# A change to a kernel

A Trainium2 kernel in Tile. Each change is traced through the code before it is run; then its result is given, and at the end why.

## The inputs

From the reference program:

~~~python
D_MODEL = 1024
BATCH = 1
SEQ = 2048
DEPTH = 1
CTX_LEN = 256
GRID_W = 64
CHUNK = 64
N_DIR = 2
GLA_HEADS = 4
GLA_DK = 64
GLA_DV = 128
GLA_RANK = 16
GLA_TAU = 16.0
GLA_QK = GLA_HEADS * GLA_DK
GLA_V = GLA_HEADS * GLA_DV
GDN_HEADS = 4
GDN_DK = 128
GDN_DV = 128
GDN_QK = GDN_HEADS * GDN_DK
GDN_V = GDN_HEADS * GDN_DV
CONV_K = 3
CONV_CH = 2 * GDN_QK + GDN_V
EPS = 1e-6
SPLIT_SIZES = (GLA_QK, GLA_QK, GLA_V, GLA_V, N_DIR * GLA_RANK,
               GDN_QK, GDN_QK, GDN_V, GDN_V, N_DIR * GDN_HEADS, N_DIR * GDN_HEADS,
               2 * D_MODEL)
D_IN = sum(SPLIT_SIZES)
kernel_name = 'hybrid_gla_gdn_prefix_dit_block'
_drawn_inputs = setup_inputs
def setup_inputs(seed: int = 0) -> dict:
    key = jax.random.key(seed)
    ks = jax.random.split(key, 24)
    def nrm(k, shape, scale):
        return jax.random.normal(k, shape, jnp.float32) * scale
    dt = jnp.exp(jax.random.uniform(ks[13], (DEPTH, N_DIR, GDN_HEADS), jnp.float32, np.log(1e-3), np.log(1e-1)))
    return {
        'x': nrm(ks[0], (BATCH, SEQ, D_MODEL), 1.0),
        'c': nrm(ks[1], (BATCH, D_MODEL), 1.0),
        'ctx': nrm(ks[2], (BATCH, CTX_LEN, D_MODEL), 1.0),
        'c_ctx': nrm(ks[3], (D_MODEL,), 1.0),
        'w_mod': nrm(ks[4], (DEPTH, D_MODEL, 3 * D_MODEL), 0.5 * D_MODEL ** -0.5),
        'b_mod': nrm(ks[5], (DEPTH, 3 * D_MODEL), 0.02),
        'norm_g': 1.0 + nrm(ks[6], (DEPTH, D_MODEL), 0.05),
        'w_in': nrm(ks[7], (DEPTH, D_MODEL, D_IN), D_MODEL ** -0.5),
        'gla_up': nrm(ks[8], (DEPTH, N_DIR, GLA_RANK, GLA_QK), GLA_RANK ** -0.5),
        'gla_ub': nrm(ks[9], (DEPTH, N_DIR, GLA_QK), 0.1),
        'gla_onorm': 1.0 + nrm(ks[10], (DEPTH, GLA_DV), 0.05),
        'gdn_conv': nrm(ks[11], (DEPTH, CONV_K, CONV_K, CONV_CH), 1.0 / CONV_K),
        'gdn_a_log': jnp.log(jax.random.uniform(ks[12], (DEPTH, N_DIR, GDN_HEADS), jnp.float32, 1.0, 16.0)),
        'gdn_dt_bias': dt + jnp.log(-jnp.expm1(-dt)),
        'gdn_onorm': 1.0 + nrm(ks[14], (DEPTH, GDN_DV), 0.05),
        'w_gla_out': nrm(ks[15], (DEPTH, GLA_V, D_MODEL), GLA_V ** -0.5),
        'w_gdn_out': nrm(ks[16], (DEPTH, GDN_V, D_MODEL), GDN_V ** -0.5),
        'b_gate': nrm(ks[17], (DEPTH, 2 * D_MODEL), 0.1),
        'w_o': nrm(ks[18], (DEPTH, D_MODEL, D_MODEL), D_MODEL ** -0.5),
        'final_g': 1.0 + nrm(ks[19], (D_MODEL,), 0.05),
    }
def setup_inputs(seed=0):
    import zlib
    import numpy as np
    out = dict(_drawn_inputs(seed))
    spreads = {}
    factors = {'ctx': 8.0,
     'c_ctx': 8.0,
     'b_mod': 4.245,
     'norm_g': 4.161,
     'gla_up': 2.947,
     'gla_ub': 8.0,
     'gla_onorm': 8.0,
     'gdn_a_log': 3.315,
     'gdn_onorm': 8.0,
     'b_gate': 8.0}
    for name, (base, spread) in spreads.items():
        noise = np.random.default_rng([zlib.crc32(name.encode()), seed]).standard_normal(out[name].shape)
        drawn = base * np.exp(spread * noise) if base else spread * noise
        out[name] = __import__('jax').numpy.asarray(drawn.astype(out[name].dtype))
    for name, factor in factors.items():
        out[name] = (out[name] * factor).astype(out[name].dtype)
    return out
~~~

## The kernel

This version passes the check below. Parts that the changes do not touch are left out, as marked.

~~~python
import itertools
import math
from contextlib import ExitStack
import numpy as np
import concourse.bass as bass
import concourse.tile as tile
from concourse import mybir
from concourse._compat import with_exitstack
F32 = mybir.dt.float32
F32R = mybir.dt.float32r
F16 = mybir.dt.float16
BF16 = mybir.dt.bfloat16
# ... lines 13 to 16 left out
PSUM = bass.MemoryType.PSUM
DRAM = bass.MemoryType.DRAM
P = 128
D = 1024
KD = D // P
CTX = 256
SEQ = 2048
T = CTX + SEQ
NCH = T // P
NLAT = SEQ // P
NCTX = CTX // P
EPS = 1e-6
GW = 64
GH = SEQ // GW
C_AQ, C_AK, C_AV, C_AG, C_ALR = 0, 256, 512, 1024, 1536
C_BQ, C_BK, C_BV, C_BG, C_BB, C_MG = 1568, 2080, 2592, 3104, 3616, 3632
LEVELS = (64, 32, 16, 8, 4, 2, 1)
# ... lines 34 to 77 left out
class Build:
    def __init__(self, ctx, tc, io, out, dbg=None):
        self.ctx, self.tc, self.nc, self.io, self.out = ctx, tc, tc.nc, io, out
        self.dbg = dbg or {}
    def pool(self, name, bufs=1, space=None, ctx=None, side=None):
        kw = {} if space is None else {"space": space}
        if side is not None:
            kw["side"] = side
        return (ctx or self.ctx).enter_context(self.tc.tile_pool(name=name, bufs=bufs, **kw))
    def consts(self):
        nc, io = self.nc, self.io
        cp = self.pool("const")
        self.cp = cp
        self.kf = cp.tile([P, 5 * P], F32, name="kf")
        nc.sync.dma_start(self.kf, io["kf"][:, 0:5 * P])
        self.ident = self.kf[:, K_ID:K_ID + P]
# ... lines 94 to 102 left out
    def split(self, dst_hi, dst_lo, src, hi="scalar", lo="gpsimd"):
        nc = self.nc
        if hi == "scalar":
            nc.scalar.copy(dst_hi, src)
        else:
            nc.vector.tensor_copy(dst_hi, src)
        getattr(nc, lo).tensor_tensor(dst_lo, src, dst_hi.bitcast(F32), op=ALU.subtract)
    def act_set(self, name):
        self.tc.keep_in_program_order(self.nc.scalar.preload_act_table_set(name))
# ... lines 112 to 117 left out
        nc.scalar.activation(r, b, AF.Exp, scale=-0.5)
# ... lines 119 to 123 left out
    def phase_mod(self, xload):
        nc, io = self.nc, self.io
        cp = self.cp
        rows = 8 + 8 + 24 + 8 + 16 + 2
# ... lines 128 to 133 left out
        with ExitStack() as ctx:
            tp = self.pool("mod", 1, ctx=ctx)
            wp = self.pool("modw", 3, ctx=ctx)
# ... lines 137 to 145 left out
            ct = tp.tile([108, P], F32, name="ct")
# ... lines 147 to 176 left out
    def x_tile(self, c):
        nc, io = self.nc, self.io
        x = self.xp.tile([P, D], F32, name="x")
        src = io["ctx"][0, c * P:(c + 1) * P, :] if c < NCTX else io["x"][0, (c - NCTX) * P:(c - NCTX + 1) * P, :]
# ... lines 181 to 184 left out
    def phase_front(self, ctx, actx):
        nc, io = self.nc, self.io
        hp = self.pool("hT", 1, ctx=ctx)
        hc = self.pool("hTc", 1, ctx=actx, side="right")
        tiles = [(2 + 4 * i, 4, 0) for i in range(4)] + [(0, 2, 1)]
        self.hT = []
        for (c0, n, which) in tiles:
            pool = hc if which else hp
            self.hT.append((c0 * P, n * P, pool.tile([P, KD, n * P], F32R, name=f"hi{c0}"),
# ... lines 194 to 200 left out
        self.wz = self.pool("wz", 2, ctx=ctx)
        self.zs = self.pool("zs", 3, ctx=ctx)
        self.wr = self.pool("wr", 2, ctx=actx)
        self.pz = self.pool("pz", 5, PSUM, ctx=actx)
        pp = self.pool("hp", 3, PSUM, ctx=rctx)
        for ti, (c0, n, which) in enumerate(tiles):
            _, _, hi, lo = self.hT[ti]
            for hf in range(n // 2):
# ... lines 209 to 214 left out
                for k2 in range(KD // 2):
                    pt = pp.tile([P, 2, 256], F32, name="pt")
                    ht = self.hs.tile([P, 2, 256], F32, name="hf")
# ... lines 218 to 223 left out
                    ks = slice(2 * k2, 2 * k2 + 2)
# ... lines 225 to 230 left out
    def raw_w(self, cols):
        nc, io = self.nc, self.io
        wv = io["w_in"].rearrange("o (k p) n -> p (o k) n", p=P)
        raw = self.wr.tile([P, KD, P], F32, name="w")
        if sum(n for _, _, n in cols) < P:
            nc.gpsimd.memset(raw, 0.0)
        for (dst, src, n) in cols:
            nc.sync.dma_start(raw[:, :, dst:dst + n], wv[:, :, src:src + n])
        return raw
    def split_w(self, raw):
        hi = self.wz.tile([P, KD, P], F32R, name="wh")
        lo = self.wz.tile([P, KD, P], F32R, name="wl")
        self.split(hi, lo, raw)
        return hi, lo
    def proj(self, w, consume, tiles=None, lag=0):
        nc = self.nc
        hi, lo = w
# ... lines 248 to 278 left out
    def gates_dense(self, groups):
        nc = self.nc
        w = self.load_w(self.gate_cols(groups[0]))
        for i, g in enumerate(groups):
            eat = self.gate_eat(g)
            raw = self.raw_w(self.gate_cols(groups[i + 1])) if i + 1 < len(groups) else None
# ... lines 285 to 308 left out
    def av_group(self, j):
        nc = self.nc
        w = self.load_w([(0, C_AV + j * P, P)])
        def consume(t0, n, ps):
# ... lines 313 to 315 left out
            for i in range(n // P):
                nc.tensor.transpose(pt[:, i * P:(i + 1) * P], ob[:, i * P:(i + 1) * P], self.ident)
# ... lines 318 to 322 left out
    def small_group(self):
        nc, io, cp = self.nc, self.io, self.cp
        with ExitStack() as ctx:
            sp = self.pool("sms", 2, ctx=ctx, side="right")
            w = self.load_w([(0, C_ALR, 32), (64, C_BB, 16)])
            up = sp.tile([33, 2, 256], F32, name="up", bufs=1)
            nc.vector.memset(up, 0.0)
# ... lines 330 to 336 stand in the diff
                nc.gpsimd.memset(t, 1.0)
            def small(t0, n, ps):
                sm = sms[(t0 // 512) % 2]
                nc.scalar.copy(sm[0:32, 0:n], ps[0:32, 0:n])
                nc.scalar.copy(sm[64:80, 0:n], ps[64:80, 0:n])
                for i in range(n // P):
                    c = t0 // P + i
                    pb = self.pq.tile([P, 512], F32, name="pq")
                    nc.tensor.transpose(pb[:, 0:P], sm[:, i * P:(i + 1) * P], self.ident)
                    nc.vector.tensor_copy(bd[:, c, :], pb[:, 64:80])
# ... lines 347 to 364 left out
    def conv_group(self, which, j):
        nc, sp = self.nc, self.cs
# ... lines 367 to 396 left out
        for tap in range(3):
            wcol = self.cw[:, (3 + tap) * 12 + ch:(3 + tap) * 12 + ch + 1]
            src = zcx[:, tap:tap + CTX]
            if tap == 0:
                nc.vector.tensor_scalar(acx, src, wcol, None, op0=ALU.mult)
            else:
                nc.vector.scalar_tensor_tensor(acx, src, wcol, acx, op0=ALU.mult, op1=ALU.add)
        posts.append((acx, 0, CTX))
        R = GH // 2
        for hf in range(2):
            acc = sp.tile([P, R, GW], F32, name="acc", bufs=2)
            for tap in range(9):
                dy, dx = tap // 3, tap % 3
                wcol = self.cw[:, tap * 12 + ch:tap * 12 + ch + 1]
                src = zpad[:, hf * R + dy:hf * R + dy + R, dx:dx + GW]
                if tap == 0:
                    nc.vector.tensor_scalar(acc, src, wcol, None, op0=ALU.mult)
                else:
# ... lines 415 to 434 stand in the diff
            cs = slice((j // 4) * 512, (j // 4) * 512 + 512)
            if j % 4 == 0:
                pg = self.pq.tile([P, 512], F32, name="pq")
                br = self.cs.tile([1, 512], F32, name="sq")
                nc.sync.dma_start(br, self.io["b_mod"][:, 2 * D + cs.start:2 * D + cs.stop])
            w = self.wr.tile([P, KD, P], F32, name="w")
            nc.sync.dma_start(w, self.wm[:, :, 2 * D + j * P:2 * D + (j + 1) * P])
            o = (j % 4) * P
            for kk in range(KD):
                nc.tensor.matmul(pg[0:1, o:o + P], self.sc[:, 0, kk:kk + 1], w[:, kk, :], start=(kk == 0), stop=(kk == KD - 1))
            if j % 4 == 3:
                nc.vector.tensor_tensor(br, pg[0:1, :], br, op=ALU.add)
                nc.vector.tensor_scalar(br, br, 0.5, None, op0=ALU.mult)
                nc.sync.dma_start(self.d_gt[:, cs], br)
    def phase_proj(self):
        nc = self.nc
        with ExitStack() as ctx:
            dp = self.dp
            self.d_qkv = [dp.tile([P, 3, 4, P], F32, name=f"dqkv{c}") for c in range(NCH)]
            self.d_aqk = [dp.tile([P, 2, 2, P], F32, name=f"daqk{c}") for c in range(NCH)]
            self.d_av = [dp.tile([P, 512], F32, name=f"dav{c}") for c in range(NCH)]
            self.d_gd = [[dp.tile([P, 3, 4, P], F32, name=f"dgd{d}_{c}") for c in range(NCH)] for d in range(2)]
# ... lines 457 to 463 stand in the diff
            self.pq = self.pool("pq", 3, PSUM, ctx=actx)
            self.small_group()
            self.cs = self.pool("cs", 2, ctx=actx, side="right")
            self.zpad = self.cs.tile([P, GH + 2, GW + 2], F32, name="zpad", bufs=1)
# ... lines 468 to 474 stand in the diff
                for j in range(4):
                    post = self.conv_group(which, j)
# ... lines 477 to 491 stand in the diff
            self.ppe = self.pool("pbe", 2, PSUM, ctx=bctx)
            self.ppl = self.pool("pbl", 3, PSUM, ctx=bctx)
            self.wr = self.pool("wrb", 1, ctx=bctx)
            self.gdn_consts(self.pool("gdc", 1, ctx=bctx))
            self.wk = self.pool("gdw", 2, ctx=bctx)
            self.act_set("exp_and_others")
            dense = self.gates_dense([g for g in range(24) if not 8 <= g < 12])
            order = [0, 1] + [c for s in range(NLAT // 2) for c in (2 + s, NCH - 1 - s)]
            total = 20 * 4 * 6
            done, cur = 0, None
            for i in range(NCH + 1):
                gens = []
                if cur is not None:
                    gens += [(self.gdn_solve(d, cur[0], cur[1][d]), 16) for d in range(2)]
# ... lines 506 to 512 stand in the diff
                self.weave(gens)
                cur = nxt
            for _ in dense:
                pass
    def scalars(self, bd, sp, pq):
        nc, io, cp = self.nc, self.io, self.cp
        ad = cp.tile([P, 2, 8], F32, name="ad")
        nc.sync.dma_start(ad[:, 0, :], io["gdn_a_log"].rearrange("o d h -> o (d h)").broadcast_to([P, 8]))
        nc.sync.dma_start(ad[:, 1, :], io["gdn_dt_bias"].rearrange("o d h -> o (d h)").broadcast_to([P, 8]))
        nc.scalar.activation(ad[:, 0, :], ad[:, 0, :], AF.Exp)
        N8 = [P, NCH, 8]
        sc = lambda nm, dt=F32: cp.tile(N8, dt, name=nm)
        self.beta, self.negeg, self.ek, self.egl = sc("beta"), sc("negeg"), sc("ek"), sc("egl")
# ... lines 526 to 533 left out
        nc.scalar.activation(e, bb, AF.Exp, scale=-1.0)
# ... lines 535 to 539 left out
        nc.scalar.activation(e, e, AF.Exp, scale=-1.0)
# ... lines 541 to 553 left out
        self.split(self.ghi, self.glo, g, hi="vector", lo="vector")
# ... lines 555 to 572 left out
    def mask_tiles(self, mp):
        nc, io = self.nc, self.io
        self.ki = mp.tile([P, 2, len(MASK_LEVELS), 64], I32, name="kit")
        nc.sync.dma_start(self.ki.rearrange("p d l t -> p (d l t)"), io["ki"])
        self.mk = {}
        for i, m in enumerate(MASK_LEVELS):
            for d in range(2):
                self.mk[d, m] = self.ki[:, d, i, :]
    def gdn_consts(self, mp):
        nc, io = self.nc, self.io
        self.mask_tiles(mp)
        self.m01 = mp.tile([P, 2, P], F32R, name="m01")
        self.neg = mp.tile([P, 2, P], BF16, name="neg")
# ... lines 586 to 591 stand in the diff
            nc.sync.dma_start(w.rearrange("p a b -> p (a b)"), io["kf"][:, K_NEG:K_N])
            nc.vector.tensor_copy(self.neg, w[:, 0:4:2, :])
        nc.vector.tensor_copy(self.m01[:, 0], self.kf[:, K_GT:K_GT + P])
        nc.vector.tensor_copy(self.m01[:, 1], self.kf[:, K_LT:K_LT + P])
        nc.vector.tensor_copy(self.idb, self.ident)
        nc.vector.tensor_copy(self.id16, self.ident.unsqueeze(1).broadcast_to([P, 4, P]))
        nc.vector.tensor_scalar(self.nid16, self.ident, -1.0, None, op0=ALU.mult)
    def gla_consts(self, mp):
# ... lines 600 to 620 stand in the diff
    def heads(ap):
        return ap.rearrange("p (h t) -> p h t", h=4)
    @staticmethod
    def flat(ap):
# ... lines 625 to 628 left out
    def pred(self, out, mask, data, m):
        B = [P, 4, 64 // m, m]
        mv = mask.rearrange("p (j i) -> p j i", i=m).unsqueeze(1).broadcast_to(B)
        self.nc.vector.copy_predicated(out, mv, data)
    def blockput(self, dst, src, d, m):
        nc = self.nc
# ... lines 635 to 641 stand in the diff
        return t[:, c, 4 * d:4 * d + 4].unsqueeze(2).broadcast_to([P, 4, P])
    def gdn_front(self, c, rs):
        nc, wk = self.nc, self.wk
        B4 = [P, 4, P]
        full = lambda ap: ap.unsqueeze(1).broadcast_to(B4)
        qk = wk.tile([P, 2, 4, P], F32, name="gqk", bufs=1)
# ... lines 648 to 655 stand in the diff
            rr = []
            for g in (self.ghi, self.glo):
                t = wk.tile(B4, F32R, name="R")
                nc.gpsimd.tensor_tensor(t, self.bc(g, c, d).bitcast(F32), full(m_r), op=ALU.mult)
                rr.append(t)
            n = wk.tile(B4, F32, name="n32", bufs=3)
            nc.gpsimd.tensor_tensor(n, self.bc(self.negb, c, d), full(st), op=ALU.mult)
            yield
# ... lines 664 to 666 left out
            nc.tensor.matmul(self.heads(ps), self.idb, full(self.neg[:, d]), start=False, stop=True)
            t = wk.tile(B4, F32, name="dec")
# ... lines 669 to 694 left out
        for d in range(2):
            kt = wk.tile(B4, F32, name="tm")
# ... lines 697 to 706 left out
    def gdn_solve(self, d, c, r):
        nc, wk = self.nc, self.wk
        B4 = [P, 4, P]
# ... lines 710 to 715 left out
        ps = self.pl()
# ... lines 717 to 722 left out
        for m in (2, 4, 8, 16, 32, 64):
# ... lines 724 to 731 left out
            pw = ps[:, 256:512].rearrange("p (h t) -> p h t", h=4)
# ... lines 733 to 739 left out
        ps = self.pl()
        pf = self.heads(ps)
        nc.tensor.matmul(ps, self.nid16, self.flat(U), start=True, stop=False)
# ... lines 743 to 749 left out
        ps = self.pl()
# ... lines 751 to 755 left out
        ps = self.pl()
# ... lines 757 to 765 left out
    def gdn_load(self, d, c, r):
        nc, kp = self.nc, self.kp
        r["d"], r["c"] = d, c
        need_o = c >= NCTX
        a = 0 if need_o else 1
        qk = kp.tile([P, 2, 4, P], F32, name="qk", bufs=4)
# ... lines 772 to 778 left out
    def gdn_scan(self, r, need_o):
        nc, wk = self.nc, self.wk
        d, c = r["d"], r["c"]
        S = self.Sb[d]
        B4 = [P, 4, P]
        col = lambda t, h: t[:, c, 4 * d + h:4 * d + h + 1]
# ... lines 785 to 795 left out
        if need_o:
            l = c - NCTX
            prev = self.prev_o(1, l)
            po = self.heads(self.pv())
            for h in range(4):
                nc.tensor.matmul(po[:, h], r["qT"][:, h, :], S[:, h], start=True, stop=True)
            oi = self.op.tile(B4, F32, name="oi", bufs=4)
            for h in range(4):
                if prev is None:
                    nc.scalar.mul(oi[:, h], po[:, h], col(self.eg, h))
                else:
                    nc.vector.scalar_tensor_tensor(oi[:, h], po[:, h], col(self.eg, h), prev[:, h], op0=ALU.mult, op1=ALU.add)
            yield
        ps = self.heads(self.pv())
        for h in range(4):
            nc.tensor.matmul(ps[:, h], r["ub"][:, h], rhs[:, h], start=True, stop=True)
# ... lines 812 to 826 stand in the diff
            po = self.heads(self.pv())
            for h in range(4):
                nc.tensor.matmul(po[:, h], r["at"][:, h], vn[:, h], start=True, stop=True)
            nc.vector.tensor_tensor(oi, po, oi, op=ALU.add)
# ... lines 831 to 842 stand in the diff
        nc.sync.dma_start(g, self.d_g[c][:, d, :])
        gh = wk.tile([P, 256], F32R, name="gh")
        gl = wk.tile([P, 256], F32R, name="gl")
# ... lines 846 to 918 stand in the diff
        S = self.Sa[d]
        ps = self.pv()
        for h in range(4):
            ct, hp = h // 2, h % 2
            nc.tensor.matmul(ps[64 * hp:64 * hp + 64, ct * P:(ct + 1) * P], r["kt"][:, 64 * h:64 * h + 64],
                             r["v"][:, h * P:(h + 1) * P], start=True, stop=True)
        S2 = self.st.tile([P, 2, P], F32, name=f"Sa{d}")
        for ct in range(2):
            pc = ps[:, ct * P:(ct + 1) * P]
            if S is None:
                nc.vector.tensor_copy(S2[:, ct], pc)
            else:
                nc.vector.scalar_tensor_tensor(S2[:, ct], S[:, ct], r["dec"][:, ct:ct + 1], pc, op0=ALU.mult, op1=ALU.add)
        self.Sa[d] = S2
        yield
# ... lines 934 to 949 stand in the diff
        if l not in self.seen[i]:
            return None
        t = self.op.tile([P, 4, P], F32, name="prev")
        self.nc.sync.dma_start(t.rearrange("p h t -> p (h t)"), self.d_o[i][l])
        return t
    def put_o(self, i, l, o):
# ... lines 956 to 958 left out
        else:
            yield from self.finish(i, l, o)
    def finish(self, mi, l, src):
        nc, wk = self.nc, self.wk
# ... lines 963 to 971 left out
        nc.scalar.activation(ss, ss, AF.Exp, scale=-0.5)
        nc.gpsimd.tensor_tensor(src, src, ss.unsqueeze(2).broadcast_to([P, 4, P]), op=ALU.mult)
# ... lines 974 to 981 left out
        nc.sync.dma_start(self.d_y[l // 2, :, mi * 4:mi * 4 + 4, (l % 2) * P:(l % 2) * P + P], y)
        yield
    @staticmethod
    def weave(gens):
        live = [[0.0, 1.0 / n, i, g] for i, (g, n) in enumerate(gens)]
        while live:
            x = min(live, key=lambda e: (e[0] + e[1], e[2]))
            try:
                next(x[3])
                x[0] += x[1]
            except StopIteration:
                live.remove(x)
# ... lines 994 to 1006 stand in the diff
            self.op = self.pool("op", 2, ctx=ctx)
# ... lines 1008 to 1016 stand in the diff
            prev = None
            for si in range(len(order) + 1):
                gens = []
                if prev is not None:
                    for (a, b, need) in prev:
                        gens.append((self.gdn_scan(b, need), 12))
                        gens.append((self.gla_scan(a, need), 8))
                cur = []
                if si < len(order):
                    for d in range(2):
                        c = order[si][d]
# ... lines 1028 to 1062 stand in the diff
                    ps = pp.tile([P, 512], F32, name="pm")
                    for half in range(2):
                        i = 0
                        for k in range(4 * half, 4 * half + 4):
                            for (wi, yy) in ((0, yh), (0, yl), (1, yh)):
                                nc.tensor.matmul(ps[:, half * 256:half * 256 + 256], wab[wi][:, k, j * P:(j + 1) * P],
                                                 yy[:, k, :], start=(i == 0), stop=(i == 11))
                                i += 1
                    t = sp.tile([P, 2, 256], F32, name="mt")
                    nc.vector.scalar_tensor_tensor(t, ga, 1.0, ps.rearrange("p (a t) -> p a t", a=2), op0=ALU.add, op1=ALU.mult)
                    m = sp.tile([P, 256], F32, name="mm")
                    nc.gpsimd.tensor_tensor(m, t[:, 0], t[:, 1], op=ALU.add)
                    self.split(mh[:, j], ml[:, j], m)
                for i in range(2):
# ... lines 1077 to 1080 left out
                    for n in range(2):
                        ps = pp.tile([P, 512], F32, name="po")
# ... lines 1083 to 1088 left out
                        cs = slice(n * 512, (n + 1) * 512)
# ... lines 1090 to 1099 left out
def tile_layer(ctx, tc, io, out, dbg=None, stop=99):
    b = Build(ctx, tc, io, out, dbg)
    b.consts()
    b.dp = b.pool("dram", 1, DRAM)
# ... lines 1104 to 1113 left out
def kernel(**inputs):
# ... lines 1115 to 1120 left out
    io = {n[3:]: nc.dram_tensor(n, a.shape, mybir.dt.from_np(a.dtype), kind="ExternalInput").ap() for n, a in arrays.items()}
# ... lines 1122 to 1126 left out
~~~

## The check

Each version is built for the chip and then run in the instruction-level simulator with its race detector on. The run must end, and the outputs must be finite and agree with the reference within bounds. A version can fail by a data race, a semaphore race, a deadlock, NaN or inf, wrong values, a read of memory that it has not written, or a refusal by the build. The simulator fills memory that was never written with NaN and refuses most reads of bytes that still belong to an earlier tile. Tile gives a tile its slot at its first write; tiles of one tag take their slots in the order in which the code first writes them, while other ready work may be reordered; a deadlock over slots is found when the kernel is built. The race detector takes semaphore waits and drains, with what follows from them, as order. Queue order serves between TensorE's matmuls and transposes, except in the row-tile case below; on another engine it does not order a compute instruction's write after an earlier compute instruction's read, whatever the distance. It also counts as data races, when nothing orders them, two engines on one PSUM bank and 32-partition quadrant, reads included; two matmuls from different row tiles of one tiling mode into one bank and quadrant; and two Pool instructions in which different Q7 cores both read or both write the same 16 partitions, the cores being counted from each operand's start partition. A wait on an engine's compute instruction covers its earlier compute instructions. Most reads of SBUF or PSUM bytes last written under another tensor's name are refused, padding included.

## Change 1, to the kernel above

~~~diff
--- before.py
+++ after.py
@@ -330,7 +330,7 @@
             for d in range(2):
                 nc.sync.dma_start(up[16 * d:16 * d + 16, d, :], io["gla_up"][0, d])
                 nc.sync.dma_start(up[32:33, d, :], io["gla_ub"][0, d:d + 1, :])
-            bd = cp.tile([P, NCH, 16], F32, name="bd")
+            bd = sp.tile([P, NCH, 16], F32, name="bd", bufs=1)
             self.act_set("natural_log_exp_and_others")
             sms = [sp.tile([P, 512], F32, name=f"sm{i}", bufs=1) for i in range(2)]
             for t in sms:
@@ -415,20 +415,6 @@
                     nc.vector.scalar_tensor_tensor(acc, src, wcol, acc, op0=ALU.mult, op1=ALU.add)
             posts.append((acc.rearrange("p r w -> p (r w)"), CTX + hf * R * GW, R * GW))
         return lambda: [post(*p) for p in posts]
-    def out_split(self, j):
-        nc, io = self.nc, self.io
-        raw = self.wr.tile([P, KD, P], F32, name="w")
-        cols = slice((j % 8) * P, (j % 8) * P + P)
-        if j < 8:
-            for i, n in enumerate(("w_gla_out", "w_gdn_out")):
-                nc.sync.dma_start(raw[:, 4 * i:4 * i + 4, :], io[n][0, :, cols].rearrange("(k p) n -> p k n", p=P))
-        else:
-            nc.sync.dma_start(raw, io["w_o"][0, :, cols].rearrange("(k p) n -> p k n", p=P))
-        hi = self.wz.tile([P, KD, P], F32R, name="wh")
-        lo = self.wz.tile([P, KD, P], F32R, name="wl")
-        self.split(hi, lo, raw)
-        nc.sync.dma_start(self.d_ow[j // 8][0][:, :, cols], hi.bitcast(F32))
-        nc.sync.dma_start(self.d_ow[j // 8][1][:, :, cols], lo.bitcast(F32))
     def gt_row(self):
         nc = self.nc
         for j in range(8):
@@ -457,7 +443,6 @@
             self.d_vt = [dp.tile([P, 4, P], F32, name=f"dvt{c}") for c in range(NCH)]
             self.d_g = [dp.tile([P, 2, 256], F32, name=f"dg{c}") for c in range(NCH)]
             self.d_gate = dp.tile([SEQ // 256, P, 24, 256], F32, name="dgate")
-            self.d_ow = [[dp.tile([P, KD, D], F32, name=f"dow{i}{k}") for k in range(2)] for i in range(2)]
             self.d_gt = dp.tile([1, D], F32, name="dgt")
             actx = ctx.enter_context(ExitStack())
             self.phase_front(ctx, actx)
@@ -468,7 +453,6 @@
             self.zcx = self.cs.tile([P, CTX + 2], F32, name="zcx", bufs=1)
             nc.gpsimd.memset(self.zpad, 0.0)
             nc.gpsimd.memset(self.zcx, 0.0)
-            side = [lambda j=j: self.out_split(j) for j in range(16)]
             fill = [lambda: self.gla_group(1, 1)] + [lambda j=j: self.av_group(j) for j in range(4)]
             n = 0
             for which in range(3):
@@ -477,15 +461,10 @@
                     fl = fill.pop(0)() if fill and n % 2 == 0 else None
                     if n == 0:
                         self.gt_row()
-                    else:
-                        side.pop(0)()
                     post()
                     if fl:
                         fl()
-                        side.pop(0)()
                     n += 1
-            while side:
-                side.pop(0)()
             actx.close()
             bctx = ctx.enter_context(ExitStack())
             self.pz = self.pool("pzb", 3, PSUM, ctx=bctx)
@@ -506,7 +485,7 @@
                 nxt = None
                 if i < NCH:
                     nxt = (order[i], ({}, {}))
-                    gens.append((self.gdn_front(nxt[0], nxt[1]), 9))
+                    gens.append((self.gdn_front(nxt[0], nxt[1]), 10))
                 want = total * (i + 1) // (NCH + 1)
                 gens.append((itertools.islice(dense, want - done), want - done))
                 done = want
@@ -586,6 +565,11 @@
         self.idb = mp.tile([P, P], BF16, name="idb")
         self.id16 = mp.tile([P, 4, P], F16, name="id16")
         self.nid16 = mp.tile([P, P], F16, name="nid16")
+        self.bones = mp.tile([P, 2], F32, name="bones")
+        nc.vector.memset(self.bones, 0.0)
+        nc.vector.memset(self.bones[0:64, 0:1], 1.0)
+        nc.vector.memset(self.bones[64:128, 1:2], 1.0)
+        self.diag = self.cp.tile([P, NLAT, 4], F32, name="diag")
         with ExitStack() as ctx:
             sp = self.pool("mcs", 1, ctx=ctx)
             w = sp.tile([P, 4, P], F32, name="kn")
@@ -600,21 +584,20 @@
         nc, io = self.nc, self.io
         self.mask_tiles(mp)
         self.wt = mp.tile([P, 2, 9, P], F32R, name="wt")
-        self.bones = mp.tile([P, 2], F32, name="bones")
         with ExitStack() as ctx:
             sp = self.pool("mcs", 1, ctx=ctx)
             w = sp.tile([P, K_NEG - K_W], F32, name="kw")
             nc.sync.dma_start(w, io["kf"][:, K_W:K_NEG])
             nc.vector.tensor_copy(self.wt.rearrange("p a b c -> p (a b c)"), w)
-        nc.vector.memset(self.bones, 0.0)
-        nc.vector.memset(self.bones[0:64, 0:1], 1.0)
-        nc.vector.memset(self.bones[64:128, 1:2], 1.0)
+        self.atb = [mp.tile([P, 4, P], F32, name=f"atb{i}") for i in range(3)]
+        for t in self.atb:
+            nc.gpsimd.memset(t, 0.0)
     def pe(self):
         return self.ppe.tile([P, 512], F32, name="pe")
     def pl(self):
         return self.ppl.tile([P, 512], F32, name="pl")
     def pg(self):
-        return self.ppg.tile([P, 512], F32, name="pg")
+        return self.ppg.tile([P, 2, 2, P], F32, name="pg")
     def pv(self):
         return self.ppv.tile([P, 512], F32, name="pv")
     @staticmethod
@@ -635,7 +618,7 @@
         if m == 64:
             rows = slice(0, 64) if d == 0 else slice(64, 128)
             cols = slice(64, 128) if d == 0 else slice(0, 64)
-            nc.vector.tensor_copy(dst[rows, :, cols], src[rows])
+            nc.scalar.copy(dst[rows, :, cols], src[rows])
         else:
             self.pred(self.later(dst, d, m), self.mk[d, m], src.rearrange("p h (j i) -> p h j i", i=m), m)
     def bc(self, t, c, d):
@@ -648,8 +631,18 @@
         nc.sync.dma_start(qk, self.d_qkv[c][:, 0:2])
         vc = wk.tile(B4, F32, name="gv", bufs=1)
         nc.sync.dma_start(vc, self.d_qkv[c][:, 2])
+        if c >= NCTX:
+            a = wk.tile(B4, F32R, name="R").bitcast(F32)
+            nc.sync.dma_start(a, self.d_aqk[c].rearrange("p a b t -> p (a b) t"))
         kq = qk.rearrange("p a h t -> p h a t")
         dec, n32 = [], []
+        if c >= NCTX:
+            nc.gpsimd.tensor_tensor(a[:, 0:2], a[:, 0:2], a[:, 2:4], op=ALU.mult)
+            pd = self.pe()
+            for ct in range(2):
+                nc.tensor.matmul(pd[:, 2 * ct:2 * ct + 2], a[:, ct], self.bones, start=True, stop=True)
+            nc.vector.tensor_scalar(self.diag[:, c - NCTX, :], pd[:, 0:4], 2.0, None, op0=ALU.mult)
+            yield
         for d in range(2):
             m_r = self.kf[:, (K_LE, K_GE)[d]:(K_LE, K_GE)[d] + P]
             st = self.kf[:, (K_LT, K_GT)[d]:(K_LT, K_GT)[d] + P]
@@ -812,15 +805,16 @@
         vn = wk.tile(B4, F32, name="vn")
         nc.vector.tensor_tensor(vn, ps, self.bc(self.beta, c, d), op=ALU.mult)
         yield
+        S2 = self.st.tile(B4, F32, name=f"Sb{d}")
+        if S is not None:
+            nc.gpsimd.tensor_tensor(S2, S, self.bc(self.egl, c, d), op=ALU.mult)
         ps = self.heads(self.pv())
         for h in range(4):
             nc.tensor.matmul(ps[:, h], r["kt"][:, h], vn[:, h], start=True, stop=True)
-        S2 = self.st.tile(B4, F32, name=f"Sb{d}")
-        for h in range(4):
-            if S is None:
-                nc.vector.tensor_copy(S2[:, h], ps[:, h])
-            else:
-                nc.vector.scalar_tensor_tensor(S2[:, h], S[:, h], col(self.egl, h), ps[:, h], op0=ALU.mult, op1=ALU.add)
+        if S is None:
+            nc.vector.tensor_copy(S2, ps)
+        else:
+            nc.vector.tensor_tensor(S2, S2, ps, op=ALU.add)
         self.Sb[d] = S2
         yield
         if need_o:
@@ -831,12 +825,12 @@
             yield
             yield from self.put_o(1, l, oi)
     def gla_prep(self, d, c, r):
-        nc, wk, kp = self.nc, self.wk, self.kp
+        nc, wk, kp = self.nc, self.gw, self.kp
         r["d"], r["c"] = d, c
         need_o = c >= NCTX
-        qk = kp.tile([P, 2, 2, P], F32, name="aqk", bufs=2)
+        qk = wk.tile([P, 2, 2, P], F32, name="aqk")
         nc.sync.dma_start(qk.rearrange("p a b t -> p (a b t)"), self.d_aqk[c].rearrange("p a b t -> p (a b t)"))
-        v = kp.tile([P, 512], F32, name="av", bufs=3)
+        v = kp.tile([P, 512], F32, name="av", bufs=4)
         nc.sync.dma_start(v, self.d_av[c])
         r["v"] = v
         g = wk.tile([P, 256], F32, name="g")
@@ -846,73 +840,65 @@
         self.split(gh, gl, g)
         yield
         last = P - 1 if d == 0 else 0
-        dec = kp.tile([P, 2], F32, name="dec", bufs=3)
+        dec = kp.tile([P, 2], F32, name="dec", bufs=4)
         ke = wk.tile([P, 2, P], F32, name="ke")
-        qe = self.qez[d][c % 2]
-        ql = self.qz[d]
         q, k = qk[:, 0], qk[:, 1]
-        kls = []
-        if need_o:
-            qkp = wk.tile([P, 2, P], F32, name="qkp")
-            nc.gpsimd.tensor_tensor(qkp, q, k, op=ALU.mult)
-        for ct in range(2):
-            E = wk.tile([P, 9, P], F32, name="E")
-            for b in range(3):
+        E = wk.tile([P, 9, 2, P], F32, name="E")
+        for b in range(3 if need_o else 1):
+            n = 3 if need_o else 2
+            for ct in range(2):
                 ps = self.pe()
-                w = self.wt[:, d, 3 * b:3 * b + 3, :].rearrange("p a t -> p (a t)")
-                nc.tensor.matmul(ps[:, 0:384], gh[:, ct * P:(ct + 1) * P], w, start=True, stop=False)
-                nc.tensor.matmul(ps[:, 0:384], gl[:, ct * P:(ct + 1) * P], w, start=False, stop=True)
-                nc.scalar.activation(E[:, 3 * b:3 * b + 3, :].rearrange("p a t -> p (a t)"), ps[:, 0:384], AF.Exp,
+                w = self.wt[:, d, 3 * b:3 * b + n, :].rearrange("p a t -> p (a t)")
+                nc.tensor.matmul(ps[:, 0:n * P], gh[:, ct * P:(ct + 1) * P], w, start=True, stop=False)
+                nc.tensor.matmul(ps[:, 0:n * P], gl[:, ct * P:(ct + 1) * P], w, start=False, stop=True)
+                nc.scalar.activation(E[:, 3 * b:3 * b + n, ct, :], ps[:, 0:n * P].rearrange("p (a t) -> p a t", a=n), AF.Exp,
                                      scale=1.0 / 16)
                 yield
-            nc.vector.tensor_copy(dec[:, ct:ct + 1], E[:, 0, last:last + 1])
-            nc.gpsimd.tensor_tensor(ke[:, ct], E[:, 1, :], k[:, ct], op=ALU.mult)
-            if not need_o:
-                continue
-            kl = wk.tile([P, 7, P], F32, name="kl", bufs=3)
-            kls.append(kl)
-            nc.gpsimd.tensor_tensor(kl, E[:, 2:9, :], k[:, ct].unsqueeze(1).broadcast_to([P, 7, P]), op=ALU.mult)
+            if b == 0:
+                nc.vector.tensor_copy(dec, E[:, 0, :, last])
+                nc.gpsimd.tensor_tensor(ke, E[:, 1], k, op=ALU.mult)
+        r["dec"] = dec
+        if need_o:
+            qe = kp.tile([P, 2, P], F32, name="qe", bufs=4)
+            nc.gpsimd.tensor_tensor(qe, E[:, 0], q, op=ALU.mult)
+            r["qe"] = qe
+            if d == 0:
+                at = kp.tile([P, 4, P], F32, name="aat", bufs=3)
+                nc.gpsimd.tensor_tensor(at, self.diag[:, c - NCTX, :].unsqueeze(2).broadcast_to([P, 4, P]),
+                                        self.ident.unsqueeze(1).broadcast_to([P, 4, P]), op=ALU.mult)
+            else:
+                at = self.atb[c % 3]
+            r["at"] = at
+            ql = self.qz[d]
+            sp = lambda ap, m: ap.rearrange("p c (j e i) -> p c j e i", e=2, i=m)
+            e = 1 if d == 0 else 0
             for i, m in enumerate(LEVELS):
-                for h in range(2):
-                    rows = slice(64 * h, 64 * h + 64)
-                    e = 1 if d == 0 else 0
-                    el = E[rows, 2 + i, :].rearrange("p (j e i) -> p j e i", e=2, i=m)[:, :, e, :]
-                    qq = q[rows, ct].rearrange("p (j e i) -> p j e i", e=2, i=m)[:, :, e, :]
-                    nc.vector.tensor_tensor(ql[rows, ct, i, h, :].rearrange("p (j i) -> p j i", i=m), el, qq, op=ALU.mult)
+                for hp in range(2):
+                    rows = slice(64 * hp, 64 * hp + 64)
+                    nc.vector.tensor_tensor(ql[rows, i, :, hp, :].rearrange("p c (j i) -> p c j i", i=m),
+                                            sp(E[rows, 2 + i], m)[:, :, :, e, :], sp(q[rows], m)[:, :, :, e, :], op=ALU.mult)
+                ek = sp(E[:, 2 + i], m)[:, :, :, 1 - e, :]
+                nc.gpsimd.tensor_tensor(ek, ek, sp(k, m)[:, :, :, 1 - e, :], op=ALU.mult)
                 if i == 3:
                     yield
-            for h in range(2):
-                rows = slice(64 * h, 64 * h + 64)
-                nc.gpsimd.tensor_tensor(qe[rows, ct, h, :], E[rows, 0, :], q[rows, ct], op=ALU.mult)
-        r["dec"], r["qe"] = dec, qe
         pt = self.pe()
         for ct in range(2):
             nc.tensor.transpose(pt[:, ct * P:(ct + 1) * P], ke[:, ct, :], self.ident)
-        kt = kp.tile([P, 256], F32, name="akt", bufs=3)
+        kt = kp.tile([P, 256], F32, name="akt", bufs=4)
         nc.scalar.copy(kt, pt[:, 0:256])
         r["kt"] = kt
         yield
         if not need_o:
             return
-        pd = self.pg()
-        for ct in range(2):
-            nc.tensor.matmul(pd[:, 2 * ct:2 * ct + 2], qkp[:, ct], self.bones, start=True, stop=True)
-        at = kp.tile([P, 4, P], F32, name="aat", bufs=3)
-        nc.vector.tensor_tensor(at, pd[:, 0:4].unsqueeze(2).broadcast_to([P, 4, P]),
-                                self.ident.unsqueeze(1).broadcast_to([P, 4, P]), op=ALU.mult)
-        yield
-        for i in range(0, 7, 2):
+        for i0 in (0, 2, 4, 6):
             ps = self.pg()
-            for ii in range(i, min(i + 2, 7)):
-                pw = ps[:, (ii - i) * 256:(ii - i) * 256 + 256]
+            for i in range(i0, min(i0 + 2, 7)):
                 for ct in range(2):
-                    nc.tensor.matmul(pw[:, ct * P:(ct + 1) * P], kls[ct][:, ii, :],
-                                     ql[:, ct, ii].rearrange("p h t -> p (h t)"), start=True, stop=True)
-            for ii in range(i, min(i + 2, 7)):
-                pw = ps[:, (ii - i) * 256:(ii - i) * 256 + 256]
-                self.blockput(at, pw.rearrange("p (h t) -> p h t", h=4), d, LEVELS[ii])
+                    nc.tensor.matmul(ps[:, i - i0, ct], E[:, 2 + i, ct, :], ql[:, i, ct].rearrange("p h t -> p (h t)"),
+                                     start=True, stop=True)
+            for i in range(i0, min(i0 + 2, 7)):
+                self.blockput(at, ps[:, i - i0].rearrange("p c (h t) -> p (c h) t", h=2), d, LEVELS[i])
             yield
-        r["at"] = at
     def gla_scan(self, r, need_o):
         nc, wk = self.nc, self.wk
         d, c = r["d"], r["c"]
@@ -934,16 +920,18 @@
         if need_o:
             l = c - NCTX
             prev = self.prev_o(0, l)
-            po = self.heads(self.pv())
-            for h in range(4):
-                ct, hp = h // 2, h % 2
-                nc.tensor.matmul(po[:, h], r["at"][:, h], r["v"][:, h * P:(h + 1) * P], start=True, stop=False)
-                nc.tensor.matmul(po[:, h], r["qe"][:, ct, hp, :], S[:, ct], start=False, stop=True)
             o = self.op.tile([P, 4, P], F32, name="oi", bufs=4)
-            if prev is None:
-                nc.scalar.copy(o, po)
-            else:
-                nc.vector.tensor_tensor(o, prev, po, op=ALU.add)
+            for hp in range(2):
+                po = self.heads(self.pv())[:, 0:2]
+                rows = slice(64 * hp, 64 * hp + 64)
+                for ct in range(2):
+                    h = 2 * ct + hp
+                    nc.tensor.matmul(po[:, ct], r["at"][:, h], r["v"][:, h * P:(h + 1) * P], start=True, stop=False)
+                    nc.tensor.matmul(po[:, ct], r["qe"][rows, ct, :], S[rows, ct], start=False, stop=True)
+                if prev is None:
+                    nc.scalar.copy(o[:, hp:4:2], po)
+                else:
+                    nc.vector.tensor_tensor(o[:, hp:4:2], prev[:, hp:4:2], po, op=ALU.add)
             yield
             yield from self.put_o(0, l, o)
     def prev_o(self, i, l):
@@ -994,13 +982,7 @@
     def phase_mix(self):
         nc = self.nc
         with ExitStack() as ctx:
-            mp = self.pool("mix", 1, ctx=ctx)
-            self.gla_consts(mp)
-            self.act_set("natural_log_exp_and_others")
-            self.qz = [mp.tile([P, 2, 7, 2, 64], F32, name=f"qz{d}") for d in range(2)]
-            self.qez = [[mp.tile([P, 2, 2, P], F32, name=f"qez{d}{i}") for i in range(2)] for d in range(2)]
-            for t in self.qz + self.qez[0] + self.qez[1]:
-                nc.gpsimd.memset(t, 0.0)
+            gctx = ctx.enter_context(ExitStack())
             dp = self.dp
             self.d_y = dp.tile([NLAT // 2, P, 8, 256], F32, name="dy")
             self.d_o = [[dp.tile([P, 512], F32, name=f"do{i}_{l}") for l in range(NLAT)] for i in range(2)]
@@ -1008,9 +990,16 @@
             self.st = self.pool("st", 2, ctx=ctx)
             self.wk = self.pool("wk", 2, ctx=ctx)
             self.kp = self.pool("kp", 2, ctx=ctx)
+            mp = self.pool("mix", 1, ctx=gctx, side="right")
+            self.gla_consts(mp)
+            self.qz = [mp.tile([P, 7, 2, 2, 64], F32, name=f"qz{d}") for d in range(2)]
+            for t in self.qz:
+                nc.gpsimd.memset(t, 0.0)
+            self.gw = self.pool("gw", 2, ctx=gctx, side="right")
+            self.act_set("natural_log_exp_and_others")
             self.ppe = self.pool("ppe", 2, PSUM, ctx=ctx)
-            self.ppg = self.pool("ppg", 2, PSUM, ctx=ctx)
             self.ppv = self.pool("ppv", 4, PSUM, ctx=ctx)
+            self.ppg = self.pool("ppg", 2, PSUM, ctx=gctx)
             self.seen = [{}, {}]
             self.Sa, self.Sb = [None, None], [None, None]
             order = [(0, 1), (1, 0)] + [(2 + s, NCH - 1 - s) for s in range(NLAT)]
@@ -1028,35 +1017,52 @@
                         a, b = {}, {}
                         self.gdn_load(d, c, b)
                         cur.append((a, b, c >= NCTX))
-                    gens.append((itertools.chain(*[self.gla_prep(d, order[si][d], cur[d][0]) for d in range(2)]), 36))
+                    gens.append((itertools.chain(*[self.gla_prep(d, order[si][d], cur[d][0]) for d in range(2)]), 32))
+                else:
+                    gctx.close()
+                    self.out_weights()
                 self.weave(gens)
                 prev = cur
+    def out_weights(self):
+        nc, io = self.nc, self.io
+        wp = self.pool("owa", 1, side="right")
+        rp = self.pool("owr", 2, side="right")
+        self.wab = [wp.tile([P, 8, D], F32R, name=f"wab{i}") for i in range(2)]
+        for j in range(8):
+            cs = slice(j * P, j * P + P)
+            raw = rp.tile([P, 8, P], F32, name="wr")
+            for i, n in enumerate(("w_gla_out", "w_gdn_out")):
+                nc.sync.dma_start(raw[:, 4 * i:4 * i + 4, :], io[n][0, :, cs].rearrange("(k p) n -> p k n", p=P))
+            self.split(self.wab[0][:, :, cs], self.wab[1][:, :, cs], raw)
+        self.rp = rp
     def phase_out(self):
         nc, io = self.nc, self.io
         with ExitStack() as ctx:
             wp = self.pool("ow", 1, ctx=ctx)
-            wab = [wp.tile([P, 8, D], F32R, name=f"wab{i}") for i in range(2)]
+            wab = self.wab
             wo = [wp.tile([P, 8, D], F32R, name=f"wo{i}") for i in range(2)]
             fg = wp.tile([P, D], F32, name="fgb")
             nc.sync.dma_start(fg, io["final_g"].unsqueeze(0).broadcast_to([P, D]))
             gtb = wp.tile([P, D], F32, name="gtb")
             nc.sync.dma_start(gtb, self.d_gt[0:1, :].broadcast_to([P, D]))
-            for i in range(2):
-                for q in range(4):
-                    ks = slice(2 * q, 2 * q + 2)
-                    for k, t in enumerate((wab, wo)[i]):
-                        nc.gpsimd.dma_start(t[:, ks, :], self.d_ow[i][k][:, ks, :])
             yp = self.pool("oy", 1, ctx=ctx)
             sp = self.pool("os", 2, ctx=ctx)
             pp = self.pool("opp", 4, PSUM, ctx=ctx)
-            for b in (3, 4, 2, 5, 1, 6, 0, 7):
-                y = yp.tile([P, 8, 256], F32, name="y")
-                nc.sync.dma_start(y, self.d_y[b])
+            for bi, b in enumerate((3, 4, 2, 5, 1, 6, 0, 7)):
                 yh = yp.tile([P, 8, 256], F32R, name="yh")
                 yl = yp.tile([P, 8, 256], F32R, name="yl")
-                self.split(yh, yl, y)
+                for hf in range(2):
+                    ks = slice(4 * hf, 4 * hf + 4)
+                    y = self.rp.tile([P, 8, P], F32, name="wr").rearrange("p (a b) c -> p a (b c)", b=2)
+                    nc.sync.dma_start(y, self.d_y[b][:, ks])
+                    self.split(yh[:, ks], yl[:, ks], y)
                 mh = yp.tile([P, 8, 256], F32R, name="mh")
                 ml = yp.tile([P, 8, 256], F32R, name="ml")
+                if bi == 0:
+                    for k in range(8):
+                        raw = self.rp.tile([P, 8, P], F32, name="wr").rearrange("p a b -> p (a b)")
+                        nc.sync.dma_start(raw, io["w_o"][0, k * P:k * P + P, :])
+                        self.split(wo[0][:, k, :], wo[1][:, k, :], raw)
                 for j in range(8):
                     ga = sp.tile([P, 2, 256], F32, name="ga")
                     nc.sync.dma_start(ga, self.d_gate[b][:, 8 + j:24:8, :])
~~~

### Trace

1. The hunks, in order.
- `small_group`: `bd` moves from `cp` to `sp`.
- `out_split`, `d_ow` and the `side` list are removed.
- Weave weight of `gdn_front` goes from 9 to 10.
- `gdn_consts`: gains `bones` (pool `gdc`) and `diag` [P,16,4] (pool `cp`).
- `gla_consts`: loses `bones`, gains three zeroed `atb` tiles in `mp`.
- `pg` becomes [P,2,2,128].
- `blockput`, m = 64: the copy moves to ScalarE.
- `gdn_front`: tile `a` (tag `R`), PSUM `pd`, writes `diag`.
- `gdn_scan`: `S2` is written by GpSimd, then by VectorE.
- `gla_prep`: pool `gw`, `E` [P,9,2,128] scaled in place, dense `qe`, `at` from `aat` or `atb`.
- `gla_scan`: one `pv` tile per `hp`, K = 64 matmuls.
- `phase_mix`: `mix`, `gw`, `ppg` go on `gctx`, closed in the last trip; `out_weights` is new.
- `phase_out`: `wab` inherited; `y` and `wo` staged through tag `wr`.

2. `bd`. The printed writer sits inside `small_group`'s `with`. The call to `scalars(bd, sp, pq)` is left out; it also takes `sp`, so it lies in the same scope.

3. Removed `out_split`. Its readers of `d_ow` in `phase_out` go too. The waits lost are those on `wr`, `wh`, `wl` slots and `d_ow`, which ordered no other data.

4. `a` and `diag`. The DMA writes the F32 view from an F32 source, so nothing is cast on the Sync queue. All four planes are written; planes 0:2 become q·k. `matmul(pd[:, 2*ct:2*ct+2], a[:, ct], self.bones)` gives columns 0:2 and 2:4, head 2·ct+hp; the second `start` clears bits, not data. Can tag `R` (2 slots) deadlock? `a` is last read by these matmuls, which need no other `R` tile, so its slot frees for the second `rr` tile. `order` covers c = 2..17, which fills all 16 rows of `diag` before `phase_mix`.

5. The factor 2.0. The old code put the diagonal into `at` for both directions, and both outputs are summed through `prev`. Now d = 0 carries twice the diagonal and d = 1 none, against the same `v`: the sum is equal. `atb` starts at zero and each d = 1 chunk rewrites the same blocks, so diagonal and other triangle stay zero. Rotation for d = 1: c = 17, 16, 15, 14 use `atb` 2, 1, 0, 2; the scan of 17 is traced in the trip that prepares 16, two trips before slot 2 is rewritten.

6. `E`. Context chunk: b = 0, n = 2, planes 0 and 1 written for both `ct`; only `E[:, 0, :, last]` and `E[:, 1]` are read. Latent chunk: nine planes written before the level loop. Is the half that is not multiplied by k used? For d = 0, e = 1, m = 64: keys 0:64 are scaled and `rows = slice(0, 64)` is kept. For d = 1: keys 64:128 are scaled and kept. For m < 64 the mask values are left out; the unscaled rows hold the same exponentials as before. VectorE reads half e and GpSimd writes half 1−e, disjoint elements. Each operand has three free dimensions, and GpSimd touches SBUF only, from partition 0.

7. Level matmuls. `ps[:, i - i0, ct]` is [128,128]; the tile is 2048 bytes per partition, one bank. `"p c (h t) -> p (c h) t"` gives head 2c+h, as `ql[rows, i, :, hp, :]` was filled. With i0 = 0 ScalarE reads level 64 and VectorE level 32 from one bank. The Trainium skill, "PSUM — Partial Sum Buffer", states that two engines reading one bank and quadrant collide. Both reads are of one tile, and Tile serialises two engines on one bank within a tensor, so a wait lies between them.

8. `gla_scan` output. hp = 0 uses rows 0:64, hp = 1 rows 64:128, for both `qe` and `S`. Do two row tiles meet in one bank? `self.pv()` is called inside the `hp` loop, and two live tiles never share a bank. Inside one tile the pair is a 128-row matmul and one 64-row tile, different tiling modes. Reuse of a bank waits for the evacuating copy, which waited on TensorE. Group ct = 0 stops before ct = 1 starts. `o[:, 0:4:2]` and `o[:, 1:4:2]` together fill `o`.

9. `S2`. `S` None: full copy from `ps`. Otherwise GpSimd writes S·egl from SBUF and VectorE adds one PSUM input in place, a tracked read after write. Tag `Sb{d}` has two slots for `S` and `S2`, enough.

10. Last trip of `phase_mix`. `order` has 18 entries; at si = 18 `prev` holds (17, d = 0) and (2, d = 1), both with `need` true. `self.gla_scan(a, need)` only creates generators. Then `gctx.close()` and `self.out_weights()` run, and only afterwards `self.weave(gens)` traces the scans. What do they read? `kt`, `v`, `dec`, `qe` and the d = 0 `aat` are in `kp`, still open. For d = 1, `r["at"] = self.atb[2 % 3]`, and `atb` is `mp.tile(...)` with `mp = self.pool("mix", 1, ctx=gctx, side="right")`. So `matmul(po[:, ct], r["at"][:, h], ...)` reads `atb2` after its pool has closed.

11. Who owns those bytes then? `mix` was the first right-side pool: `wt` 9216, `atb` 6144, `qz` 14336 bytes, plus `ki`. `owa` opens first on the emptied right side with 2 × 32768 = 65536 bytes, which covers all of `mix`. `self.split(self.wab[0][:, :, cs], ...)` over j = 0..7 writes every byte, and is traced before the four reads of `atb2`. No printed line holds these writes behind those matmuls: they share no tile. The read thus falls on storage given to `wab`. Whether the pool exit refuses such a use or delays the release until the late reader, the Trainium skill does not say.

12. Space and `phase_out`. The last trip frees `gw` (30 KiB) and `mix` (about 32 KiB) and takes 64 + 8 KiB; the rest of the total cannot be formed. In `phase_out`, `owr` (8 KiB) replaces `y` (8 KiB). `y` as [P,4,256] matches `d_y[b][:, ks]`; `raw` as [P,1024] holds rows k·128.. of `w_o`, the old layout. `wo` is complete in trip bi = 0 before its first use. PSUM in the mix phase: 2 + 4 + 2 = 8 banks.

13. Weighing. Steps 2 to 9 and 12 close. The fault of steps 10 and 11 is fixed by trace order: the last backward scan reads `atb2` from a closed pool whose bytes pass to `wab`. The expected first failure is a refused read of bytes written under another tile's name. A refusal at build time, or a race report between the split and the matmul, ranks next; a pass would need the release to wait for the late reader.

Verdict before the run: it reads memory that it has not written, or goes out of bounds (chance of passing: 17 in 100).

### Result

The version passed the check.

## Why change 1 passed

A near version failed with a data race:

~~~text
PsumBankConflict: PSUM bank conflict (core 0): PE WRITE(pv_16076) and the earlier PE WRITE(pv_16076) both use PSUM bank 7, partitions 0-31, and nothing orders them: the earlier instruction is PE instruction #13199 and engine PE is only synchronized with PE instructions through #13190. PSUM collision: two Tensor Engine matmuls from different row tiles (stationary operands at SBUF partitions 0 and 64, tiling mode 64x128) write the same PSUM bank quadrant (partitions 0-127 and 0-127) without ordering. The PE array runs different row tiles of one tiling mode concurrently; on trn2 this is NRT error 1004 (PSUM_COLLISION) at 4 or more fp32 columns per matmul and silently wrong sums at 1-2 columns.
[cut]
~~~

From that version to this one (the hunks that bear on the fault; 9 others are left out):

~~~diff
--- before.py
+++ after.py
@@ -942,15 +921,16 @@
             l = c - NCTX
             prev = self.prev_o(0, l)
-            po = self.heads(self.pv())
-            for h in range(4):
-                ct, hp = h // 2, h % 2
+            o = self.op.tile([P, 4, P], F32, name="oi", bufs=4)
+            for hp in range(2):
+                po = self.heads(self.pv())[:, 0:2]
                 rows = slice(64 * hp, 64 * hp + 64)
-                nc.tensor.matmul(po[:, h], r["at"][:, h], r["v"][:, h * P:(h + 1) * P], start=True, stop=False)
-                nc.tensor.matmul(po[:, h], r["qe"][rows, ct, :], S[rows, ct], start=False, stop=True)
-            o = self.op.tile([P, 4, P], F32, name="oi", bufs=4)
-            if prev is None:
-                nc.scalar.copy(o, po)
-            else:
-                nc.vector.tensor_tensor(o, prev, po, op=ALU.add)
+                for ct in range(2):
+                    h = 2 * ct + hp
+                    nc.tensor.matmul(po[:, ct], r["at"][:, h], r["v"][:, h * P:(h + 1) * P], start=True, stop=False)
+                    nc.tensor.matmul(po[:, ct], r["qe"][rows, ct, :], S[rows, ct], start=False, stop=True)
+                if prev is None:
+                    nc.scalar.copy(o[:, hp:4:2], po)
+                else:
+                    nc.vector.tensor_tensor(o[:, hp:4:2], prev[:, hp:4:2], po, op=ALU.add)
             yield
             yield from self.put_o(0, l, o)
~~~

The most fragile place is the output of `gla_scan`. `qe` is now dense, so `matmul(po[:, ct], r["qe"][rows, ct, :], S[rows, ct], ...)` is a 64-row matmul, from partition 0 for hp = 0 and from 64 for hp = 1. The Trainium skill, "PSUM — Partial Sum Buffer", states that different row tiles may not write one bank together; the message agrees.

The line that keeps it right is `po = self.heads(self.pv())[:, 0:2]` inside `for hp in range(2)`. Each row tile gets its own PSUM tile, and a reused bank waits for the copy into `o[:, hp:4:2]`.

The near version took one `po = self.heads(self.pv())` for all four heads. Its message names one tile, `pv_16076`, in bank 7, with stationary operands at partitions 0 and 64 in mode 64x128: likely the `qe` matmuls of two heads with different `hp`. The kernel before the change also used one `po`, protected by the zero-padded `qez`: `r["qe"][:, ct, hp, :]` and `S[:, ct]` spanned 128 rows.

The read of `self.atb[c % 3]` after `gctx.close()` did no harm in the run. Tile schedules after the whole trace and releases a tile after all its accessors, so any reuse by `wab` likely waits for those four matmuls. On the chip this was not run.

The trace in hindsight. Step 11 went wrong: "The read thus falls on storage given to `wab`." It assumed that `gctx.close()` hands over the bytes at that point of the trace, and that `owa` "covers all of `mix`"; no address is printed. "They share no tile" looked for a data edge only and missed the release, which depends on every accessor of `atb2`, late ones included. Step 11 itself called the behaviour at pool exit unknown, yet step 13 called the fault "fixed by trace order" and rested the forecast on it.

The printed code shows the four `r["at"][:, h]` reads as ordinary traced accesses of a tile, needing nothing from `wab`, so a delayed release forms no cycle. With Tile's release rule, that closes the suspicion.

Step 8 found the real risk and the closing line. The byte counts in steps 11 and 12 (9216, 6144, 14336, 65536, 30 KiB) recount correctly.

To carry over. When a Tile change closes a pool before the last traced reader of one of its tiles, check whether that reader depends on the tile that takes the space, and do not treat the close as the moment of reuse. When padded 128-row matmuls become 64-row ones, check that each row tile writes its own PSUM tile.
